# A change to a kernel

A Trainium2 kernel in raw Bass. Each change is traced through the code before it is run; then its result is given, and at the end why.

## The inputs

From the reference program:

~~~python
D_MODEL = 1024
BATCH = 1
SEQ = 512
DEPTH = 2
GRID_W = 64
CTX_LEN = 256
N_EVEN = (DEPTH + 1) // 2
N_ODD = DEPTH // 2
EPS = 1e-6
ML_HEADS = 4
ML_DK = 64
ML_DV = 128
ML_CHUNK = 64
SC_WIDTH = D_MODEL // 2
CONV_K = 3
HYB_SIZES = (ML_HEADS * ML_DK, ML_HEADS * ML_DK, ML_HEADS * ML_DV, ML_HEADS * ML_DV, 4 * ML_HEADS, SC_WIDTH, SC_WIDTH, SC_WIDTH)
HYB_IN = sum(HYB_SIZES)
HYB_OUT = ML_HEADS * ML_DV + SC_WIDTH
ATT_HEADS = 16
KV_HEADS = 4
HEAD_DIM = 64
ATT_IN = (ATT_HEADS + 2 * KV_HEADS) * HEAD_DIM
Q_BLOCK = 128
ROPE_THETA = 10000.0
MLP_HIDDEN = 4 * D_MODEL
MEM_LEN = 256
ROPE_THETA_2 = 500000.0
MLA_HEADS = 8
MLA_NOPE = 64
MLA_ROPE = 32
MLA_V = 64
MLA_Q_LORA = 384
MLA_KV_LORA = 256
DIFF_HEADS = 8
DIFF_D = 64
DIFF_ROT = DIFF_D // 4
MEM_HEADS = 4
MEM_HD = 128
N_BRANCH = 3
D_FF = 4 * D_MODEL
DEEPNORM_ALPHA = (2 * DEPTH) ** 0.25
DEEPNORM_BETA = (8 * DEPTH) ** -0.25
LN_EPS = 1e-5
MLA_OUT = MLA_HEADS * MLA_V
DIFF_QK = DIFF_HEADS * 2 * DIFF_D
def setup_inputs(seed=0):
    out = dict(first_inputs(seed))
    for name, value in second_inputs(seed + 1).items():
        if name != "x":
            out[name + "_2"] = value
    return out
def setup_inputs(seed=0):
    import zlib
    import numpy as np
    out = dict(_drawn_inputs(seed))
    spreads = {}
    factors = {'mlstm_norm_g': 5.931,
     'q_norm_g': 8.0,
     'k_norm_g': 8.0,
     'b_gate_2': 8.0,
     'mla_q_norm_2': 8.0,
     'mla_kv_norm_2': 8.0,
     'mla_w_uq_2': 3.527,
     'diff_lambda_2': 5.394,
     'diff_subln_2': 8.0}
    for name, (base, spread) in spreads.items():
        noise = np.random.default_rng([zlib.crc32(name.encode()), seed]).standard_normal(out[name].shape)
        drawn = base * np.exp(spread * noise) if base else spread * noise
        out[name] = __import__('jax').numpy.asarray(drawn.astype(out[name].dtype))
    for name, factor in factors.items():
        out[name] = (out[name] * factor).astype(out[name].dtype)
    return out
~~~

## The kernel

This version passes the check below. Parts that the changes do not touch are left out, as marked.

~~~python
from contextlib import ExitStack, contextmanager
import concourse.bass as bass
from concourse import mybir
F32, F32R, I32 = mybir.dt.float32, mybir.dt.float32r, mybir.dt.int32
ACT, ALU, AXX = mybir.ActivationFunctionType, mybir.AluOpType, mybir.AxisListType.X
P = 128
D, KT = 1024, 8
CTX, SEQ = 256, 512
TOK = CTX + SEQ
HALF = TOK // 2
X0 = CTX
EPS, LN_EPS = 1e-6, 1e-5
# ... lines 13 to 18 stand in the diff
PARTS = ((0, CTX, 1), (X0, SEQ, 0))
class Count:
    def __init__(self, credit=0):
        self.base, self.k = credit, 0
    def next(self, n=1):
        self.k += n
        return self.base + self.k
class Tiles:
    def __init__(self, done, entered, free=None):
        self.done, self.entered, self.free = done, entered, free
        self.at, self.count, self.uses = 0, Count(), [Count() for _ in range(4)]
    def take(self, pe):
        b = self.at % 4
        self.at += 1
        pe.wait_ge(self.free[b], self.uses[b].next())
        return b
    def look(self, eng):
        b = self.at % 4
        self.at += 1
        eng.wait_ge(self.done, self.count.next())
        return b
    def skip(self, n=1):
        self.at += n
        self.count.next(n)
@contextmanager
def repeat(eng, trips, tiles, n_tiles, counts=(), chain=None):
    shape = ((1, n_tiles),) if isinstance(n_tiles, int) else n_tiles
    if tiles.free is None:
        pairs = [(tiles.count, sum(t * n for t, n in shape))]
    else:
        pairs = [(tiles.uses[b], sum(t * ((n - b + 3) // 4) for t, n in shape)) for b in range(4)]
    pairs += list(counts)
    if chain:
        pairs.append((chain[1], chain[2]))
    starts = [(c.base, c.k) for c, _ in pairs]
    tiles.at = 0
    eng.sem_inc(tiles.entered, 1)
    with eng.Fori(0, trips) as i:
        for (c, s), (b, k) in zip(pairs, starts):
            c.base, c.k = b + k + i * s, 0
        yield i
        if chain:
            eng.wait_ge(chain[0], chain[1].base + chain[1].k)
            assert chain[1].k < chain[2], chain[1].k
            eng.sem_inc(chain[0], chain[2] - chain[1].k)
            chain[1].k = chain[2]
        for c, s in pairs:
            assert c.k == s, (c.k, s, [x is c for x, _ in pairs].index(True), len(pairs))
    tiles.at = 0
    for (c, s), (b, k) in zip(pairs, starts):
        c.base, c.k = b, k + trips * s
def build(nc, a, out, n_blocks, extra, stop=99):
    with ExitStack() as ctx:
        def sb(name, shape, dt=F32):
            return ctx.enter_context(nc.sbuf_tensor(name, shape, dt))
        def sem(name):
            return ctx.enter_context(nc.semaphore(name))
        psum = ctx.enter_context(nc.psum_tensor("psum", [P, 8, 512], F32))
        X = sb("X", [P, KT, TOK])
        Hh, Hl = sb("Hh", [P, KT, TOK], F32R), sb("Hl", [P, KT, TOK], F32R)
        Gh, Gl = sb("Gh", [P, KT, TOK], F32R), sb("Gl", [P, KT, TOK], F32R)
        raw = sb("raw", [P, 2, WORDS])
        Wh, Wl = sb("Wh", [P, 2, WORDS], F32R), sb("Wl", [P, 2, WORDS], F32R)
        M = sb("M", [P, 4096])
        hand = sb("hand", [P, 2, 512])
        Ph, Pl = sb("Ph", [P, 2, 512], F32R), sb("Pl", [P, 2, 512], F32R)
        Qh, Ql = sb("Qh", [P, 512], F32R), sb("Ql", [P, 512], F32R)
        Kh, Kl = sb("Kh", [P, TOK], F32R), sb("Kl", [P, TOK], F32R)
        Vh, Vl = sb("Vh", [P, 6, P], F32R), sb("Vl", [P, 6, P], F32R)
        diag = sb("diag", [P, 4, P], F32R)
        S0, S1 = sb("S0", [P, 512]), sb("S1", [P, 512])
        tab = sb("tab", [P, 4 * SEQ])
        const = sb("const", [P, CONST_COLS])
        ident, ones, bones, rot0, rot1, rot2 = (const[:, i * P:(i + 1) * P] for i in range(6))
        onesr = sb("onesr", [P, P], F32R)
        vec = sb("vec", [P, NVEC])
        lvec = sb("lvec", [P, NLVEC])
        mod = sb("mod", [P, 12, KT, 2])
        sc = sb("sc", [P, 64])
        acol = sb("acol", [P, 2, 6, 4])
        D32 = tab[:, 1280:1536].rearrange("p (d t) -> p d t", d=2)
# ... lines 100 to 106 stand in the diff
        bank_free = [sem(f"bank_free{b}") for b in range(4)]
        acc_done, acc_free = sem("acc_done"), sem("acc_free")
        handed, hand_free = sem("handed"), sem("hand_free")
# ... lines 110 to 126 stand in the diff
            sp.wait_ge(x_final, 1)
            sp.dma_start(out.rearrange("(k p) t -> p k t", p=P), X[:, :, X0:TOK]).then_inc(stored, 16)
            sp.wait_ge(stored, 16)
        @block.gpsimd
        def _(pool):
            pool.sem_inc(w_low, 2)
            with pool.Fori(0, n_blocks // 2) as i:
                for s in range(2):
                    pool.wait_ge(w_high, 2 * i + s + 1)
                    pool.tensor_tensor(Wl[:, s], raw[:, s], Wh[:, s].bitcast(F32), ALU.subtract).then_inc(w_low, 1)
# ... lines 137 to 145 left out
    for name, width in items:
# ... lines 147 to 149 left out
NVEC, NLVEC = VEC[None], LVEC[None]
# ... lines 151 to 157 left out
SECOND_READY = 13 + 4 * 14 + 1 + 4 * 28 + 1 + 2 * 8 + 1 + 1 + 2 + 8 + 4 * 8 + 2
SECOND_TILES = ((1, 10), (4, 24), (1, 16), (4, 44), (1, 16), (2, 18), (1, 26), (4, 16), (1, 2))
# ... lines 160 to 164 left out
def act_program(nc, block, v, n_blocks, extra, stop):
    X, M, hand, raw, Wh, psum, vec, lvec, sc, tab = (v[n] for n in ("X", "M", "hand", "raw", "Wh", "psum", "vec", "lvec", "sc", "tab"))
    S0, S1, D32 = v["S0"], v["S1"], v["D32"]
    handed, hand_free, a_chain, for_act = v["handed"], v["hand_free"], v["a_chain"], v["for_act"]
    @block.scalar
    def _(act):
# ... lines 171 to 176 stand in the diff
            act.wait_ge(v["w_landed"][s], landed[s].next(16))
            act.activation(Wh[:, s], raw[:, s], ACT.Copy).then_inc(v["w_high"], 1)
        def give(src, func, n, p=slice(0, P), pieces=None, **kw):
            s = slots[0] % 2
            slots[0] += 1
            act.wait_ge(hand_free, given.next())
            if pieces is None:
                pieces = ((slice(0, n), src, kw),)
            for cols, one, k in pieces:
                last = act.activation(hand[p, s, cols], one, func, **k)
# ... lines 187 to 195 stand in the diff
                b = tiles.look(act)
            next_weights()
            return b
        def norm(segs, mean=False):
            if mean:
                from_bank(tiles.look(act), segs[0][1], ACT.Copy, scale=1.0 / D)
            act.wait_ge(for_act, wants.next())
# ... lines 203 to 207 left out
        def mlp(segs):
            n = len(segs)
            with loop(4, 16 * n, 16, 8 * n, 0):
                for m in range(KT):
                    bs = [tiles.look(act) for _ in segs]
                    next_weights()
                    for b, (t0, w) in zip(bs, segs):
# ... lines 215 to 236 stand in the diff
        if stop < 2:
            return last_weights()
        used(2)
        for d in range(2):
            act.wait_ge(for_act, wants.next())
            act.activation(tab[0:4, 0:TOK], tab[0:4, 0:TOK], ACT.Exp, scale=-1.0).then_inc(a_chain, 1)
            act.wait_ge(a_chain, own.next())
            give(tab[0:4, 0:512], ACT.Ln, 512, slice(0, 4), bias=sc[0:4, 62:63])
            give(tab[0:4, 512:TOK], ACT.Ln, TOK - 512, slice(0, 4), bias=sc[0:4, 62:63])
            act.wait_ge(for_act, wants.next())
            act.activation(M[0:4, (2 + d) * TOK:(3 + d) * TOK], tab[0:4, 0:TOK], ACT.Exp, scale=-1.0).then_inc(v["rows_done"], 1)
            tiles.skip(1)
        for h in range(ML_HEADS):
            used(2)
            used(2)
            for group, n in ((0, CTX), (1, SEQ)):
                tiles.skip(2)
                for kt, dirs in ML_KEYS[group]:
                    act.wait_ge(for_act, wants.next())
                    for d in dirs:
# ... lines 257 to 261 left out
                        else:
                            pieces = [(slice(dg, dg + P), D32[:, j], bias)]
                            rest = (dg + P, hi) if d == "f" else (lo, dg)
                            if rest[0] < rest[1]:
# ... lines 266 to 271 stand in the diff
                tiles.skip(2)
            for _ in range(2):
# ... lines 274 to 287 left out
            return last_weights()
# ... lines 289 to 295 stand in the diff
            tiles.skip(1)
            used()
            for qt in range(2):
                used()
# ... lines 300 to 306 stand in the diff
            return last_weights()
        norm(X_SEGS)
# ... lines 309 to 311 left out
        act.wait_ge(for_act, wants.next())
        act.dma_start(M[:, 0:512].bitcast(I32), v["a"]["pos"]).then_inc(v["layer_loaded"], 16)
        for j in range(2):
            for t in (2 * j + 1, 2 * j):
                act.wait_ge(for_act, wants.next())
                act.activation(tab[:, t * 512:(t + 1) * 512], S0[:], ACT.Sin).then_inc(v["sines"], 1)
        act.wait_ge(for_act, wants.next())
# ... lines 319 to 331 stand in the diff
            bs = []
            for j in range(2 if paired else 1):
                b = used()
                from_bank(b, SEQ, ACT.Sigmoid, bias=lvec[:, LVEC["b_gate"] + i * KT + m + j:LVEC["b_gate"] + i * KT + m + j + 1])
            used(2 if paired else 1)
    b = tiles.look(act)
    for j in range(2):
        give(psum[:, b, j:j + 1], ACT.Exp, 1)
    for _ in range(6):
        used()
# ... lines 342 to 354 stand in the diff
            used()
# ... lines 356 to 370 stand in the diff
    norm(X_SEGS, mean=True)
    mlp(X_SEGS)
    norm(X_SEGS, mean=True)
def pe_program(nc, block, v, n_blocks, stop):
    Hh, Hl, Gh, Gl, Wh, Wl = (v[n] for n in ("Hh", "Hl", "Gh", "Gl", "Wh", "Wl"))
    Ph, Pl, Qh, Ql, Kh, Kl, Vh, Vl = (v[n] for n in ("Ph", "Pl", "Qh", "Ql", "Kh", "Kl", "Vh", "Vl"))
    psum, S0, S1, M, tab, diag, onesr = (v[n] for n in ("psum", "S0", "S1", "M", "tab", "diag", "onesr"))
    ones, bones, ident, rot0, rot1, rot2 = (v[n] for n in ("ones", "bones", "ident", "rot0", "rot1", "rot2"))
    @block.tensor
    def _(pe):
        tiles = Tiles(v["tile_done"], v["loops_entered"], v["bank_free"])
        n_block, low, ready, acc = [0], Count(2), Count(), Count()
        p_slot = [0]
        def weights(width=P):
            s = n_block[0] % 2
            n_block[0] += 1
            pe.wait_ge(v["w_low"], low.next())
            return tuple(w[:, s].rearrange("p (k m) -> p k m", m=width) for w in (Wh, Wl))
        def loop(trips, n_tiles, n_blocks, n_ready, n_acc=0):
            return repeat(pe, trips, tiles, n_tiles, [(low, n_blocks), (ready, n_ready), (acc, n_acc)])
        def wait_ready(n=1):
            pe.wait_ge(v["for_pe"], ready.next(n))
        def mm3(dst, a, b, first, last):
            pe.matmul(dst, a[0], b[0], start=first, stop=False)
            pe.matmul(dst, a[0], b[1], start=False, stop=False)
            return pe.matmul(dst, a[1], b[0], start=False, stop=last)
        def project(w, cols, act, t0, n, per_k=None, ks=range(KT), m=P):
            b = tiles.take(pe)
            for k in ks:
                if per_k:
                    wait_ready(per_k)
                mm = mm3(psum[0:m, b, 0:n], (w[0][:, k, cols], w[1][:, k, cols]),
                         (act[0][:, k, t0:t0 + n], act[1][:, k, t0:t0 + n]), k == ks[0], k == ks[-1])
            mm.then_inc(v["tile_done"], 1)
        def project_tokens(w, cols, act_tile, token_tiles, ks=range(KT)):
# ... lines 406 to 411 left out
            mm.then_inc(v["tile_done"], 1)
        def exact(dst_rows, n, lhsT, rhs):
            b = tiles.take(pe)
            pe.matmul(psum[0:dst_rows, b, 0:n], lhsT, rhs, start=True, stop=True).then_inc(v["tile_done"], 1)
# ... lines 416 to 423 left out
        def mlp(segs):
            n = len(segs)
            with loop(4, 16 * n, 16, KT * n):
# ... lines 427 to 430 left out
                for m in range(KT):
                    w = weights()
                    for j, (t0, width) in enumerate(segs):
# ... lines 434 to 440 stand in the diff
                    b = tiles.take(pe)
# ... lines 442 to 475 stand in the diff
        if stop < 2:
# ... lines 477 to 481 left out
        for d in range(2):
            wait_ready()
            b = tiles.take(pe)
            for tt in range(6):
                mm = pe.matmul(psum[:, b, 4 * tt:4 * tt + 4], v["arow"][0:4, tt * P:(tt + 1) * P], ident[0:4, 0:4], start=True, stop=True)
            mm.then_inc(v["tile_done"], 1)
        pe.wait_ge(v["rows_done"], 2)
        for h in range(ML_HEADS):
# ... lines 490 to 497 left out
            for group, g0, n in ((0, 0, CTX), (1, X0, SEQ)):
# ... lines 499 to 504 left out
                pe.wait_ge(v["acc_free"], acc.next())
                def values(kt, d, count):
# ... lines 507 to 515 left out
                    pe.matmul(psum[:, 6 + j, c], onesr[:], Pl[:, s, c], start=False, stop=last).then_inc(v["acc_done"], 1)
                left = {d: sum(d in dirs for _, dirs in steps) for d in "fb"}
                for kt, dirs in steps + ((None, ""),):
                    if kt is not None:
                        b = tiles.take(pe)
                        keys = slice(kt * P, (kt + 1) * P)
                        mm3(psum[:, b, 0:n], (Kh[0:64, keys], Kl[0:64, keys]), (q7[0][:, g0:g0 + n], q7[1][:, g0:g0 + n]),
                            True, True).then_inc(v["tile_done"], 1)
# ... lines 524 to 545 left out
        mlp(ALL_SEGS)
        if stop < 4:
# ... lines 548 to 554 stand in the diff
            wait_ready()
# ... lines 556 to 561 left out
            for qt in range(2):
# ... lines 563 to 566 left out
                wait_ready()
# ... lines 568 to 574 stand in the diff
            project(w, slice(0, P), G, X0, SEQ)
# ... lines 576 to 579 left out
        mlp(X_SEGS)
# ... lines 581 to 587 stand in the diff
            for m in range(6):
                w = weights()
# ... lines 590 to 594 left out
                exact(P, SEQ, ones, S1[:])
# ... lines 596 to 603 stand in the diff
                    ukv = tuple(x[:, s, 288:544].rearrange("p (k m) -> p k m", m=P) for x in (Wh, Wl))
                    b = tiles.take(pe)
                    for k in range(3):
                        mm = mm3(psum[0:96, b, :], (uq[0][:, k], uq[1][:, k]), cq[k], k == 0, k == 2)
                    mm.then_inc(v["tile_done"], 1)
                    b = tiles.take(pe)
                    out = psum[:, b, :].rearrange("p (a t) -> p a t", a=2)
                    for k in range(2):
                        mm = mm3(out, (ukv[0][:, k], ukv[1][:, k]), ckv[k], k == 0, k == 1)
                    mm.then_inc(v["tile_done"], 1)
                    project_tokens(ukv, slice(64, 128),
                                   lambda part, k, tt: H[part][:, 2 * k + tt // 2, (tt % 2) * P:(tt % 2 + 1) * P],
                                   range(4), range(2))
# ... lines 617 to 625 stand in the diff
                        project(w, slice(0, P), H, X0, SEQ)
                        wait_ready()
                        exact(P, SEQ, rot2, S0[:])
                    w = weights()
# ... lines 630 to 636 stand in the diff
            with loop(2, 18, 6, 2 * 4, 2):
                for _ in range(2):
# ... lines 639 to 646 left out
            branch(2, (weights, project, wait_ready), H, G, True)
# ... lines 648 to 655 left out
def branch(i, tools, H, G, paired):
    weights, project, wait_ready = tools
    wait_ready()
    for m in range(0, KT, 2 if paired else 1):
        for _ in range(2 if paired else 1):
# ... lines 661 to 667 left out
def dve_program(nc, block, v, a, out, stop):
    X, M, tab, hand, psum, S0, S1 = (v[n] for n in ("X", "M", "tab", "hand", "psum", "S0", "S1"))
    Hh, Hl, Gh, Gl, Kh, Kl, Qh, Ql, Vh, Vl, Ph, Pl = (v[n] for n in ("Hh", "Hl", "Gh", "Gl", "Kh", "Kl", "Qh", "Ql", "Vh", "Vl", "Ph", "Pl"))
    vec, lvec, mod, sc, ident, ones, diag, acol = (v[n] for n in ("vec", "lvec", "mod", "sc", "ident", "ones", "diag", "acol"))
    D32, selh, masks, arow = v["D32"], v["selh"], v["masks"], v["arow"]
    chain_sem = v["v_chain"]
    @block.vector
    def _(dve):
        tiles = Tiles(v["tile_done"], v["loops_entered"])
        chain, took, pv = Count(), Count(), Count()
        slot, p_slot = [0], [0]
        A = sc[:, 0:16]
        def do(ins):
            ins.then_inc(chain_sem, 1)
            dve.wait_ge(chain_sem, chain.next())
        def tt(dst, x, y, op):
            do(dve.tensor_tensor(dst, x, y, op))
        def ts(dst, x, s0, op0, s1=None, op1=None):
            do(dve.tensor_scalar(dst, x, s0, s1, op0, op1) if op1 else dve.tensor_scalar(dst, x, s0, None, op0))
        def stt(dst, x, s, y, op0, op1):
            do(dve.scalar_tensor_tensor(out=dst, in0=x, scalar=s, in1=y, op0=op0, op1=op1))
        def cp(dst, x):
            do(dve.tensor_copy(dst, x))
        def split(hi, lo, x):
            cp(hi, x)
            tt(lo, x, hi.bitcast(F32), ALU.subtract)
        def split_to(hi, lo, x):
            ts(hi, x, 1.0, ALU.mult)
            tt(lo, x, hi.bitcast(F32), ALU.subtract)
        def take(n, p=slice(0, P)):
            dve.wait_ge(v["handed"], took.next())
            s = slot[0] % 2
            slot[0] += 1
            return hand[p, s, 0:n]
        def give_back():
            dve.sem_inc(v["hand_free"], 1)
        def look():
            b = tiles.look(dve)
            return b
        def free(b):
            dve.sem_inc(v["bank_free"][b], 1)
        def for_pe():
            dve.sem_inc(v["for_pe"], 1)
        def for_act():
            dve.sem_inc(v["for_act"], 1)
        def loop(trips, n_tiles, n_hand, n_pv=0, links=512):
            return repeat(dve, trips, tiles, n_tiles, [(took, n_hand), (pv, n_pv)], (chain_sem, chain, links))
        def rstd_of(dst, n, p=slice(0, P)):
# ... lines 716 to 804 left out
        def probabilities(n=SEQ, lo=0, hi=SEQ, times=None):
            dve.wait_ge(v["acc_done"], pv.next())
            s = p_slot[0] % 2
            p_slot[0] += 1
            e = take(SEQ)[:, lo:hi]
            if times is not None:
                tt(e, times, e, ALU.mult)
            split(Ph[:, s, lo:hi], Pl[:, s, lo:hi], e)
            give_back()
            for_pe()
        def sums_complete():
# ... lines 816 to 840 stand in the diff
        def values(b, dst, n_tiles, width):
# ... lines 842 to 848 stand in the diff
            free(b)
        cp(v["onesr"][:], ones)
        for i, c in enumerate((EPS, LN_EPS, 1.0)):
            do(dve.memset(sc[:, 60 + i:61 + i], c))
# ... lines 853 to 862 stand in the diff
                ts(mod[:, i, m, :], psum[:, b, 0:2], vec[:, bass.ds(i * 8 + at, 1)], ALU.add)
                free(b)
        def finish():
            dve.sem_inc(v["x_final"], 1)
# ... lines 867 to 872 stand in the diff
        t0, f = tab[0:4, 0:TOK], tab[0:4, TOK:2 * TOK]
# ... lines 874 to 909 left out
        for h in range(ML_HEADS):
# ... lines 911 to 922 left out
            for group, g0, n in ((0, 0, CTX), (1, X0, SEQ)):
# ... lines 924 to 956 left out
                dve.sem_inc(v["acc_free"], 1)
# ... lines 958 to 1004 left out
        for_act()
# ... lines 1006 to 1012 stand in the diff
                cp(k32[:, t0_:t0_ + n], psum[:, b, 0:n])
# ... lines 1014 to 1030 left out
            for qt in range(2):
# ... lines 1032 to 1041 left out
                free(b)
                tt(S0[:], S0[:], cosA, ALU.mult)
# ... lines 1044 to 1052 stand in the diff
            return finish()
        rms(X_SEGS, 1, 1, T0, T1)
# ... lines 1055 to 1078 left out
        for k in range(KT):
            half = M[:, k * CTX:(k + 1) * CTX]
# ... lines 1081 to 1087 stand in the diff
                tt(sc[0:64, 16 + j:17 + j], lvec[0:64, lam + 2 * j:lam + 2 * j + 1], lvec[0:64, lam + 2 * j + 1:lam + 2 * j + 2], ALU.mult)
            for_pe()
            b = look()
            neg_lam, gain = sc[:, 18:19], sc[:, 19:20]
# ... lines 1092 to 1128 left out
            for t in range(5):
# ... lines 1130 to 1133 left out
                else:
                    j = 2 * (t - 3)
# ... lines 1136 to 1142 stand in the diff
                    free(b)
                    for_pe()
# ... lines 1145 to 1148 left out
                    rotate_rope_rows()
# ... lines 1150 to 1156 stand in the diff
                for m in range(0, KT, step):
                    gates = [look() for _ in range(step)]
                    for j in range(step):
                        b = look()
                        dst = M[:, (m + j) * SEQ:(m + j + 1) * SEQ]
                        if n == 0:
                            tt(dst, psum[:, b, :], take(SEQ), ALU.mult)
                        else:
                            tt(S0[:], psum[:, b, :], take(SEQ), ALU.mult)
                            tt(dst, dst, S0[:], ALU.add)
                        give_back()
# ... lines 1168 to 1174 stand in the diff
                        cp(S0[:], psum[:, b, :])
                        free(b)
# ... lines 1177 to 1181 left out
                        tt(S0[:], S0[:], S1[:], ALU.add)
                        split(hi, lo, S0[:])
# ... lines 1184 to 1197 stand in the diff
                    stt(S0[:], S0[:], gain, S1[:], ALU.mult, ALU.mult)
                    split_to(Gh[:, 2 * i + e, X0:TOK], Gl[:, 2 * i + e, X0:TOK], S0[:])
            branch(1, False)
            with loop(2, 18, 4, 4) as i:
                for e in range(2):
# ... lines 1203 to 1206 left out
                    split(Kh[:, 0:CTX], Kl[:, 0:CTX], psum[:, b, 0:CTX])
                    free(b)
# ... lines 1209 to 1214 stand in the diff
                    split_to(Gh[:, 2 * i + e, X0:TOK], Gl[:, 2 * i + e, X0:TOK], S1[:])
            branch(2, True)
# ... lines 1217 to 1227 left out
            dve.sem_inc(v["layer_used"], 1)
# ... lines 1229 to 1232 left out
def weight_blocks(w):
    import numpy as np
    def block(m, cols, rows=slice(None), width=P):
        part = m[rows, cols:cols + width]
        return part.reshape(-1, P, width).transpose(1, 0, 2).reshape(P, -1)
    def joined(*cols):
        return block(np.concatenate(cols, axis=1), 0)
    def padded(x):
        return np.concatenate([x, np.zeros((x.shape[0], WORDS - x.shape[1]), x.dtype)], axis=1)
    def mlp(w1, w2):
        for q in range(4):
            for m in range(KT):
# ... lines 1245 to 1253 stand in the diff
        gates[:, 32 * kind:32 * kind + 4] = hyb[:, 1536 + 4 * kind:1540 + 4 * kind]
    yield block(gates, 0)
# ... lines 1256 to 1268 left out
        val = att[:, 1280 + 64 * g:1344 + 64 * g]
# ... lines 1270 to 1308 left out
    const = np.zeros((P, 6, P), np.float32)
# ... lines 1310 to 1318 left out
    masks = np.zeros((P, 2, P), np.float32)
# ... lines 1320 to 1326 left out
    axial = np.concatenate([np.cos(angle), np.sin(angle) * sign], axis=1).astype(np.float32)
# ... lines 1328 to 1337 left out
def kernel(**inputs):
# ... lines 1339 to 1342 left out
    const, masks, axial, inv2, sign2, lam0 = shape_constants()
    f32 = np.float32
    vec = np.zeros((P, NVEC), f32)
# ... lines 1346 to 1354 left out
    lvec = np.zeros((2, P, NLVEC), f32)
    for l in range(2):
        for name, x in (("b_gate", columns(w["b_gate_2"][l])), ("mla_q", columns(w["mla_q_norm_2"][l])),
# ... lines 1358 to 1360 left out
                        ("lam", w["diff_lambda_2"][l].T)):
# ... lines 1362 to 1373 stand in the diff
    }
# ... lines 1375 to 1381 left out
~~~

## The check

Each version is built for the chip and then run in the instruction-level simulator with its race detector on. The run must end, and the outputs must be finite and agree with the reference within bounds. A version can fail by a data race, a semaphore race, a deadlock, NaN or inf, wrong values, a read of memory that it has not written, or a refusal by the build. The simulator fills memory that was never written with NaN and refuses most reads of bytes that still belong to an earlier tile.

## Change 1, to the kernel above

~~~diff
--- before.py
+++ after.py
@@ -13,6 +13,7 @@
 ML_HEADS, ML_DV = 4, 128
 ALPHA = (2 * 2) ** 0.25
 CONST_COLS = 6 * P
+ADA_BLOCKS = 2 * 6 * KT
 WORDS = 1024
 ALL_SEGS = ((0, HALF), (HALF, HALF))
 X_SEGS = ((X0, SEQ),)
@@ -100,7 +101,6 @@
         selh = tab[:, 1536:1664]
         masks = M[:, 3072:3328].rearrange("p (d t) -> p d t", d=2)
         arow = M[:, 3328:4096]
-        silr = sb("silr", [P, 2, KT, 2], F32R)
         w_landed = [sem("w_landed0"), sem("w_landed1")]
         w_high, w_low = sem("w_high"), sem("w_low")
         tile_done = sem("tile_done")
@@ -110,17 +110,32 @@
         v_chain, a_chain = sem("v_chain"), sem("a_chain")
         for_pe, for_act = sem("for_pe"), sem("for_act")
         loaded, layer_loaded, table_free, stored = sem("loaded"), sem("layer_loaded"), sem("table_free"), sem("stored")
+        masks_loaded = sem("masks_loaded")
+        ada_landed = [sem(f"ada_landed{s}") for s in range(4)]
         x_final, loops_entered = sem("x_final"), sem("loops_entered")
         layer_used, rows_done, sines = sem("layer_used"), sem("rows_done"), sem("sines")
         block = ctx.enter_context(nc.Block())
         names = dict(locals())
         @block.sync
         def _(sp):
-            for dst, src in ((const[:], a["const"]), (vec[:], a["vec"]),
-                             (M[:, 3072:3328], a["masks"]), (X[:, :, 0:CTX], a["ctxT"].rearrange("(k p) t -> p k t", p=P)),
+            def load_ada(slot, n):
+                sp.dma_start(M[:, slot * WORDS:(slot + 1) * WORDS], a["ada"][n, :, :]).then_inc(ada_landed[slot], 16)
+            sp.dma_start(const[:], a["const"]).then_inc(loaded, 16)
+            sp.dma_start(vec[:], a["vec"]).then_inc(loaded, 16)
+            for s in range(4):
+                load_ada(s, s)
+            for dst, src in ((X[:, :, 0:CTX], a["ctxT"].rearrange("(k p) t -> p k t", p=P)),
                              (X[:, :, X0:TOK], a["xT"].rearrange("(k p) t -> p k t", p=P))):
                 sp.dma_start(dst, src).then_inc(loaded, 16)
-            with sp.Fori(0, n_blocks // 2) as i:
+            for s in range(2):
+                sp.dma_start(raw[:, s], a["wstream"][s, :, :]).then_inc(w_landed[s], 16)
+            with sp.Fori(1, ADA_BLOCKS // 4) as i:
+                for s in range(4):
+                    sp.wait_ge(tile_done, 4 * i + s - 3)
+                    load_ada(s, 4 * i + s)
+            sp.wait_ge(tile_done, ADA_BLOCKS)
+            sp.dma_start(M[:, 3072:3328], a["masks"]).then_inc(masks_loaded, 16)
+            with sp.Fori(1, n_blocks // 2) as i:
                 for s in range(2):
                     sp.wait_ge(w_low, 2 * i + s + 1)
                     sp.dma_start(raw[:, s], a["wstream"][2 * i + s, :, :]).then_inc(w_landed[s], 16)
@@ -171,6 +186,7 @@
         tiles = Tiles(v["tile_done"], v["loops_entered"])
         blocks, landed = [0], [Count(), Count()]
         slots, given, wants, own = [0], Count(), Count(), Count()
+        p_slot, pv = [0], Count()
         def next_weights():
             s = blocks[0] % 2
             blocks[0] += 1
@@ -187,9 +203,9 @@
             last.then_inc(handed, 1)
         def from_bank(b, n, func, p=slice(0, P), **kw):
             give(psum[p, b, 0:n], func, n, p, **kw)
-        def loop(trips, n_tiles, n_blocks, n_hand, n_wants):
-            assert n_blocks % 2 == 0 and n_hand % 2 == 0
-            counts = [(landed[0], 8 * n_blocks), (landed[1], 8 * n_blocks), (given, n_hand), (wants, n_wants)]
+        def loop(trips, n_tiles, n_blocks, n_hand, n_wants, n_pv=0):
+            assert n_blocks % 2 == 0 and (n_hand + n_pv) % 2 == 0
+            counts = [(landed[0], 8 * n_blocks), (landed[1], 8 * n_blocks), (given, n_hand), (wants, n_wants), (pv, n_pv)]
             return repeat(act, trips, tiles, n_tiles, counts)
         def used(n=1):
             for _ in range(n):
@@ -215,22 +231,31 @@
                         from_bank(b, w, ACT.Relu)
                 for m in range(KT):
                     used(n)
-        def attend(nk, n_score, keys_per, scale):
+        def attend(nk, keys_per, scale):
             tiles.skip(4 * keys_per)
             for kt in range(nk):
-                from_bank(tiles.look(act), SEQ, ACT.Exp, scale=scale)
+                b = tiles.look(act)
+                act.wait_ge(v["acc_done"], pv.next())
+                s, ps = slots[0] % 2, p_slot[0] % 2
+                slots[0] += 1
+                p_slot[0] += 1
+                act.activation(v["Ph"][:, ps], psum[:, b, :], ACT.Exp, scale=scale)
+                act.activation(hand[:, s], psum[:, b, :], ACT.Exp, scale=scale).then_inc(handed, 1)
+        def sums(*copies):
+            act.wait_ge(v["acc_done"], pv.base + (pv.k + 2))
+            for dst, src in copies:
+                last = act.activation(S0[dst, :], src, ACT.Copy)
+            last.then_inc(handed, 1)
         def last_weights():
             if extra:
                 act.wait_ge(v["w_low"], n_blocks - extra + 1)
                 next_weights()
-        act.wait_ge(v["loaded"], 80)
+        act.wait_ge(v["loaded"], 64)
         act.sem_inc(hand_free, 2)
+        give(vec[:, 0:16], ACT.Sigmoid, 16)
         next_weights()
         next_weights()
-        give(vec[:, 0:16], ACT.Sigmoid, 16)
-        with loop(12, 8, 8, 0, 0):
-            for m in range(8):
-                used()
+        tiles.skip(ADA_BLOCKS)
         if stop < 1:
             return last_weights()
         norm(ALL_SEGS)
@@ -266,6 +291,7 @@
                                 pieces.append((slice(*rest), S[:, rest[0]:rest[1]], bias))
                         give(None, ACT.Exp, 0, pieces=pieces)
                     tiles.skip(1)
+                    pv.next(len(dirs))
                 act.wait_ge(for_act, wants.next())
                 for j in range(2):
                     give(psum[:, 6 + j, 0:n], ACT.Abs, n)
@@ -289,7 +315,7 @@
         norm(ALL_SEGS)
         act.wait_ge(for_act, wants.next())
         act.dma_start(M[:, 0:1024], v["a"]["axial"]).then_inc(v["layer_loaded"], 16)
-        with loop(4, 68, 4, 28, 0):
+        with loop(4, 68, 4, 4, 0, 24):
             used(2)
             for _ in range(2):
                 from_bank(tiles.look(act), HALF, ACT.Sqrt, scale=1.0 / 64, bias=sc[:, 60:61])
@@ -300,7 +326,8 @@
                 from_bank(tiles.look(act), SEQ, ACT.Sqrt, scale=1.0 / 64, bias=sc[:, 60:61])
                 tiles.skip(1)
                 for _ in range(2):
-                    attend(6, SEQ, 2, 64 ** -0.5)
+                    attend(6, 2, 64 ** -0.5)
+                sums((slice(0, 64), psum[64:128, 4, :]), (slice(64, 128), psum[64:128, 5, :]))
         for m in range(KT):
             used()
         if stop < 5:
@@ -319,13 +346,13 @@
         act.dma_start(M[:, 0:2048].rearrange("p (k t) -> p k t", t=CTX),
                       v["a"]["memT"].rearrange("(k p) t -> p k t", p=P)).then_inc(v["layer_loaded"], 16)
         act.wait_ge(v["layer_loaded"], 48)
-        with loop(2, SECOND_TILES, 162, 192, 2) as l:
+        with loop(2, SECOND_TILES, 162, 192 - 104, 2, 104) as l:
             act.wait_ge(v["layer_used"], 1 + l)
             act.dma_start(lvec[:], v["a"]["lvec"][l, :, :]).then_inc(v["layer_loaded"], 16)
             act.wait_ge(v["layer_loaded"], 64 + 16 * l)
-            second_act(act, v, tiles, used, give, from_bank, loop, norm, mlp, attend, wants, next_weights)
+            second_act(act, v, tiles, used, give, from_bank, loop, norm, mlp, attend, sums)
         last_weights()
-def second_act(act, v, tiles, used, give, from_bank, loop, norm, mlp, attend, wants, next_weights):
+def second_act(act, v, tiles, used, give, from_bank, loop, norm, mlp, attend, sums):
     lvec, sc, psum = v["lvec"], v["sc"], v["psum"]
     def branch(i, paired):
         for m in range(0, KT, 2 if paired else 1):
@@ -342,13 +369,14 @@
     tiles.skip(1)
     for n in (384, 256):
         from_bank(tiles.look(act), SEQ, ACT.Sqrt, scale=1.0 / n, bias=sc[:, 60:61])
-    with loop(4, 24, 2, 8, 0):
+    with loop(4, 24, 2, 0, 0, 8):
         for _ in range(2):
             used(3)
             tiles.skip(1)
-            attend(4, SEQ, 1, 96 ** -0.5)
+            attend(4, 1, 96 ** -0.5)
+        sums((slice(0, 64), psum[64:128, 4, :]), (slice(64, 128), psum[64:128, 5, :]))
     branch(0, True)
-    with loop(4, 44, 6, 18, 0):
+    with loop(4, 44, 6, 2, 0, 16):
         for _ in range(2):
             used()
             tiles.skip(1)
@@ -356,15 +384,16 @@
             tiles.skip(1)
             used()
             for c in range(2):
-                attend(4, SEQ, 1, 64 ** -0.5)
+                attend(4, 1, 64 ** -0.5)
+            sums((slice(0, 64), psum[0:64, 5, :]), (slice(64, 128), psum[64:128, 7, :]))
             from_bank(tiles.look(act), SEQ, ACT.Sqrt, scale=1.0 / 128, bias=sc[:, 61:62])
     branch(1, False)
-    with loop(2, 18, 6, 4, 0):
+    with loop(2, 18, 6, 0, 0, 4):
         for _ in range(2):
             used()
             used()
             used()
-            attend(2, SEQ, 1, 128 ** -0.5)
+            attend(2, 1, 128 ** -0.5)
     branch(2, True)
     for m in range(KT):
         used()
@@ -434,7 +463,7 @@
                         if m == 0 and j == 0:
                             wait_ready(KT * n)
                         project(w, slice(0, P), G, t0, width)
-        def attend(rows, nk, keys_per, accs, krows=None):
+        def attend(rows, nk, keys_per, accs, wait_acc=True):
             width = nk * P // keys_per
             for qb in range(4):
                 for c in range(keys_per):
@@ -442,34 +471,43 @@
                     pe.matmul(psum[:, b, 0:width], Qh[rows, qb * P:(qb + 1) * P], Kh[rows, c * width:(c + 1) * width],
                               start=True, stop=True).then_inc(v["tile_done"], 1)
             wait_ready()
-            for kt in range(nk + 1):
-                if kt < nk:
-                    b = tiles.take(pe)
-                    keys = slice(kt * P, (kt + 1) * P)
-                    mm3(psum[:, b, :], (Kh[rows, keys], Kl[rows, keys]), (Qh[rows, :], Ql[rows, :]), True, False)
-                    pe.matmul(psum[:, b, :], onesr[:], diag[:].rearrange("p b q -> p (b q)"), start=False,
-                              stop=True).then_inc(v["tile_done"], 1)
-                if kt > 0:
-                    wait_ready()
-                    if kt == 1:
-                        pe.wait_ge(v["acc_free"], acc.next())
-                    s = p_slot[0] % 2
-                    p_slot[0] += 1
-                    first, last = kt == 1, kt == nk
-                    mm = mm3(psum[:, accs[0], :], (Vh[:, kt - 1, :], Vl[:, kt - 1, :]), (Ph[:, s], Pl[:, s]), first, last)
-                    if len(accs) == 2:
-                        pe.matmul(psum[:, accs[1], :], onesr[:], Ph[:, s], start=first, stop=False)
-                        mm = pe.matmul(psum[:, accs[1], :], onesr[:], Pl[:, s], start=False, stop=last)
-                    mm.then_inc(v["acc_done"], 1)
+            def scores(kt):
+                b = tiles.take(pe)
+                keys = slice(kt * P, (kt + 1) * P)
+                mm3(psum[:, b, :], (Kh[rows, keys], Kl[rows, keys]), (Qh[rows, :], Ql[rows, :]), True, False)
+                pe.matmul(psum[:, b, :], onesr[:], diag[:].rearrange("p b q -> p (b q)"), start=False,
+                          stop=True).then_inc(v["tile_done"], 1)
+            for kt in range(min(2, nk)):
+                scores(kt)
+            for kt in range(nk):
+                if kt + 2 < nk:
+                    scores(kt + 2)
+                wait_ready()
+                if kt == 0 and wait_acc:
+                    pe.wait_ge(v["acc_free"], acc.next())
+                s = p_slot[0] % 2
+                p_slot[0] += 1
+                first, last = kt == 0, kt == nk - 1
+                val = [x[:, kt, :] for x in (Vh, Vl)]
+                mm = mm3(psum[:, accs[0], :], val, (Ph[:, s], Pl[:, s]), first, last)
+                if len(accs) == 2:
+                    pe.matmul(psum[:, accs[1], :], onesr[:], Ph[:, s], start=first, stop=False)
+                    mm = pe.matmul(psum[:, accs[1], :], onesr[:], Pl[:, s], start=False, stop=last)
+                mm.then_inc(v["acc_done"], 1)
         def h_tokens(part, k, tt):
             return H[part][:, k, tt * P:(tt + 1) * P]
-        pe.wait_ge(v["loaded"], 80)
+        pe.wait_ge(v["loaded"], 64)
         wait_ready()
-        sil = (v["silr"][:, 0], v["silr"][:, 1])
-        with loop(12, 8, 8, 0):
+        silu = v["sc"][:, 0:16].rearrange("p (k c) -> p k c", c=2)
+        landed = [Count() for _ in range(4)]
+        with repeat(pe, ADA_BLOCKS // 8, tiles, 8, [(c, 32) for c in landed]):
             for m in range(8):
-                w = weights()
-                project(w, slice(0, P), sil, 0, 2)
+                pe.wait_ge(v["ada_landed"][m % 4], landed[m % 4].next(16))
+                w = M[:, m % 4 * WORDS:(m % 4 + 1) * WORDS].rearrange("p (k m) -> p k m", m=P)
+                b = tiles.take(pe)
+                for k in range(KT):
+                    mm = pe.matmul(psum[:, b, 0:2], w[:, k, :], silu[:, k, :], start=k == 0, stop=k == KT - 1)
+                mm.then_inc(v["tile_done"], 1)
         if stop < 1:
             return
         stats(ALL_SEGS)
@@ -548,7 +586,7 @@
             return
         stats(ALL_SEGS)
         wait_ready(2 * KT)
-        with loop(4, 68, 4, 36, 4):
+        with loop(4, 68, 4, 36, 2):
             w = weights()
             for t0, n in ALL_SEGS:
                 project(w, slice(0, P), H, t0, n)
@@ -568,7 +606,7 @@
                 exact(P, SEQ, rot0, S0[:])
                 wait_ready()
                 for a in range(2):
-                    attend(slice(64 * a, 64 * a + 64), 6, 2, (4,))
+                    attend(slice(64 * a, 64 * a + 64), 6, 2, (4 + a,), a == 0)
         wait_ready()
         for m in range(KT):
             w = weights()
@@ -581,7 +619,7 @@
         if stop < 6:
             return
         wait_ready()
-        with loop(2, SECOND_TILES, 162, SECOND_READY, 8 + 16 + 4):
+        with loop(2, SECOND_TILES, 162, SECOND_READY, 4 + 8 + 4):
             wait_ready()
             exact(P, 2, ones[0:64, :], v["sc"][0:64, 16:18])
             wait_ready(KT)
@@ -596,8 +634,8 @@
             wait_ready()
             cq = [tuple(g[:, 4 + t, X0:TOK] for g in G) for t in range(3)]
             ckv = [tuple(h[:, 2 * t:2 * t + 2, 0:CTX] for h in H) for t in range(2)]
-            with loop(4, 24, 2, 2 * 7, 2):
-                for _ in range(2):
+            with loop(4, 24, 2, 2 * 7, 1):
+                for e in range(2):
                     w = weights()
                     s = (n_block[0] - 1) % 2
                     uq = tuple(x[:, s, 0:288].rearrange("p (k m) -> p k m", m=96) for x in (Wh, Wl))
@@ -617,9 +655,9 @@
                     wait_ready()
                     exact(96, SEQ, rot1[0:96, 0:96], S0[0:96, :])
                     wait_ready()
-                    attend(slice(0, 96), 4, 1, (4,))
+                    attend(slice(0, 96), 4, 1, (4 + e,), e == 0)
             branch(0, (weights, project, wait_ready), H, G, True)
-            with loop(4, 44, 6, 2 * 14, 4):
+            with loop(4, 44, 6, 2 * 14, 2):
                 for _ in range(2):
                     for _ in range(2):
                         w = weights()
@@ -630,7 +668,7 @@
                     project_tokens(w, slice(0, P), lambda part, k, tt: H[part][:, k, X0 + tt * P:X0 + (tt + 1) * P], range(4))
                     wait_ready()
                     for c in range(2):
-                        attend(slice(64 * c, 64 * c + 64), 4, 1, (4 + 2 * c, 5 + 2 * c))
+                        attend(slice(64 * c, 64 * c + 64), 4, 1, (4 + 2 * c, 5 + 2 * c), wait_acc=c == 0)
                     wait_ready()
                     exact(P, SEQ, ones, S1[:])
             branch(1, (weights, project, wait_ready), H, G, False)
@@ -816,25 +854,42 @@
             dve.wait_ge(v["acc_done"], pv.base + (pv.k + 2))
         def attend(nk, keys_per):
             width = nk * P // keys_per
-            for qb in range(4):
-                for c in range(keys_per):
-                    b = look()
-                    do(dve.tensor_reduce(sc[:, 20 + 2 * qb + c:21 + 2 * qb + c], psum[:, b, 0:width], AXX, ALU.max))
-                    free(b)
-                if keys_per == 2:
-                    tt(sc[:, 20 + 2 * qb:21 + 2 * qb], sc[:, 20 + 2 * qb:21 + 2 * qb], sc[:, 21 + 2 * qb:22 + 2 * qb], ALU.max)
-                ts(diag[:, qb, :], ident, sc[:, 20 + 2 * qb:21 + 2 * qb], ALU.mult, -1.0, ALU.mult)
-            for_pe()
+            open_bank = None
+            for i in range(4 * keys_per):
+                b = look()
+                dve.tensor_reduce(sc[:, 20 + i:21 + i], psum[:, b, 0:width], AXX, ALU.max).then_inc(chain_sem, 1)
+                chain.next()
+                if open_bank is not None:
+                    dve.wait_ge(chain_sem, chain.base + (chain.k - 1))
+                    free(open_bank)
+                open_bank = b
+            dve.wait_ge(chain_sem, chain.base + chain.k)
+            free(open_bank)
+            maxima = sc[:, 20:24]
+            if keys_per == 2:
+                both = sc[:, 20:28].rearrange("p (b c) -> p b c", c=2)
+                maxima = sc[:, 28:32]
+                tt(maxima, both[:, :, 0], both[:, :, 1], ALU.max)
+            dve.scalar_tensor_tensor(out=diag[:], in0=ident.unsqueeze(1).broadcast_to([P, 4, P]), scalar=-1.0,
+                                     in1=maxima.unsqueeze(2).broadcast_to([P, 4, P]), op0=ALU.mult,
+                                     op1=ALU.mult).then_inc(v["for_pe"], 1)
             for kt in range(nk):
                 tiles.skip(1)
-                probabilities()
+                pv.next()
+                s = p_slot[0] % 2
+                p_slot[0] += 1
+                e = take(SEQ)
                 free((tiles.at - 1) % 4)
-            sums_complete()
-        def head_of_64(tile, r):
-            do(dve.reciprocal(S0[0:64, :], psum[64:128, 4, :]))
-            tt(S1[r:r + 64, :], psum[0:64, 4, :], S0[0:64, :], ALU.mult)
+                dve.tensor_tensor(Pl[:, s], e, Ph[:, s].bitcast(F32), ALU.subtract).then_inc(v["for_pe"], 1)
+        def reciprocal_sums():
+            dve.wait_ge(v["handed"], took.next())
+            do(dve.reciprocal(S0[:], S0[:]))
+        def heads_of_64(tile):
+            reciprocal_sums()
+            tt(S1[0:64, :], psum[0:64, 4, :], S0[0:64, :], ALU.mult)
+            tt(S1[64:128, :], psum[0:64, 5, :], S0[64:128, :], ALU.mult)
             dve.sem_inc(v["acc_free"], 1)
-            split_to(Gh[r:r + 64, tile, X0:TOK], Gl[r:r + 64, tile, X0:TOK], S1[r:r + 64, :])
+            split_to(Gh[:, tile, X0:TOK], Gl[:, tile, X0:TOK], S1[:])
         def ones_in_v():
             do(dve.memset(Vh[:, :, 64:128].bitcast(F32), 1.0))
             do(dve.memset(Vl[:, :, 64:128].bitcast(F32), 0.0))
@@ -842,7 +897,7 @@
             split(Vh[:, dst:dst + n_tiles, 0:width], Vl[:, dst:dst + n_tiles, 0:width],
                   psum[:, b, 0:n_tiles * width].rearrange("p (a d) -> p a d", d=width))
             free(b)
-        dve.wait_ge(v["loaded"], 80)
+        dve.wait_ge(v["loaded"], 64)
         dve.sem_inc(v["acc_done"], 2)
         dve.sem_inc(v["acc_free"], 1)
         for b in range(4):
@@ -853,10 +908,8 @@
         sg = take(16)
         tt(sc[:, 0:16], vec[:, 0:16], sg, ALU.mult)
         give_back()
-        silr = v["silr"]
-        split(silr[:, 0].rearrange("p k c -> p (k c)"), silr[:, 1].rearrange("p k c -> p (k c)"), sc[:, 0:16])
         for_pe()
-        with loop(12, 8, 0, links=16) as i:
+        with loop(ADA_BLOCKS // 8, 8, 0, links=16) as i:
             for m in range(8):
                 b = look()
                 at = VEC["ada_b"] + m
@@ -867,6 +920,7 @@
         if stop < 1:
             return finish()
         T0, T1 = tab[:, 0:512], tab[:, 512:1024]
+        dve.wait_ge(v["masks_loaded"], 16)
         rms(ALL_SEGS, 0, 0, T0, T1)
         if stop < 2:
             return finish()
@@ -1006,7 +1060,7 @@
         dve.wait_ge(v["layer_loaded"], 16)
         cosA, sinA = M[:, 0:SEQ], M[:, SEQ:2 * SEQ]
         ones_in_v()
-        with loop(4, 68, 28, 24) as g:
+        with loop(4, 68, 30, 24) as g:
             k32, k2 = tab[:, 0:TOK], tab[:, TOK:2 * TOK]
             for t0_, n in ALL_SEGS:
                 b = look()
@@ -1044,9 +1098,9 @@
                 tt(S0[:], S0[:], S1[:], ALU.add)
                 split(Qh[:], Ql[:], S0[:])
                 for_pe()
-                for r in range(2):
-                    attend(6, 2)
-                    head_of_64(2 * g + qt, 64 * r)
+                attend(6, 2)
+                attend(6, 2)
+                heads_of_64(2 * g + qt)
         for_pe()
         add_gated(X_SEGS, 6 + 2)
         if stop < 5:
@@ -1081,7 +1135,7 @@
             split(Gh[:, k, 0:CTX], Gl[:, k, 0:CTX], half)
         for_pe()
         dve.sem_inc(v["layer_used"], 1)
-        with loop(2, SECOND_TILES, 192, 8 * 4 + 16 * 4 + 4 * 2, links=8192) as l:
+        with loop(2, SECOND_TILES, 192 + 4 + 8, 8 * 4 + 16 * 4 + 4 * 2, links=8192) as l:
             dve.wait_ge(v["layer_loaded"], 64 + 16 * l)
             lam = LVEC["lam"]
             for j in range(2):
@@ -1136,7 +1190,7 @@
                     split(Hh[:, j:j + 2, 0:CTX], Hl[:, j:j + 2, 0:CTX], latent[t].rearrange("p (a t) -> p a t", a=2))
             ones_in_v()
             for_pe()
-            with loop(4, 24, 8, 8) as i:
+            with loop(4, 24, 9, 8) as i:
                 for e in range(2):
                     b = look()
                     cp(S0[0:96, :], psum[0:96, b, :])
@@ -1150,7 +1204,7 @@
                     split(Qh[0:96, :], Ql[0:96, :], S0[0:96, :])
                     for_pe()
                     attend(4, 1)
-                    head_of_64(i, 64 * e)
+                heads_of_64(i)
             def branch(n, paired):
                 for_pe()
                 step = 2 if paired else 1
@@ -1168,7 +1222,7 @@
                         free(b)
                         free(gates[j])
             branch(0, True)
-            with loop(4, 44, 18, 16) as i:
+            with loop(4, 44, 20, 16) as i:
                 for e in range(2):
                     for hi, lo in ((Qh[:], Ql[:]), (Kh[:, 0:SEQ], Kl[:, 0:SEQ])):
                         b = look()
@@ -1184,14 +1238,17 @@
                     values(look(), 0, 4, P)
                     for_pe()
                     attend(4, 1)
+                    attend(4, 1)
+                    reciprocal_sums()
+                    ts(S0[64:128, :], S0[64:128, :], neg_lam[64:128, :], ALU.mult)
+                    for r in (0, 64):
+                        rows = slice(r, r + 64)
+                        tt(S1[rows, :], psum[rows, 4, :], S0[0:64, :], ALU.mult)
+                    for r in (0, 64):
+                        rows = slice(r, r + 64)
+                        tt(hand[rows, slot[0] % 2, :], psum[rows, 6, :], S0[64:128, :], ALU.mult)
                     dve.sem_inc(v["acc_free"], 1)
-                    attend(4, 1)
-                    do(dve.reciprocal(S0[:], psum[:, 5, :]))
-                    tt(S0[:], psum[:, 4, :], S0[:], ALU.mult)
-                    do(dve.reciprocal(S1[:], psum[:, 7, :]))
-                    tt(S1[:], psum[:, 6, :], S1[:], ALU.mult)
-                    dve.sem_inc(v["acc_free"], 1)
-                    stt(S0[:], S1[:], neg_lam, S0[:], ALU.mult, ALU.add)
+                    tt(S0[:], S1[:], hand[:, slot[0] % 2, :], ALU.add)
                     tt(S1[:], S0[:], S0[:], ALU.mult)
                     for_pe()
                     bank_rstd(S1[:], SEQ)
@@ -1209,6 +1266,7 @@
                     values(look(), 0, 2, P)
                     for_pe()
                     attend(2, 1)
+                    sums_complete()
                     do(dve.reciprocal(S0[:], psum[:, 5, :]))
                     tt(S1[:], psum[:, 4, :], S0[:], ALU.mult)
                     dve.sem_inc(v["acc_free"], 1)
@@ -1245,9 +1303,6 @@
                 yield block(w1, q * D + m * P)
             for m in range(KT):
                 yield block(w2, m * P, slice(q * D, (q + 1) * D))
-    for layer in range(2):
-        for m in range(6 * KT):
-            yield block(w["ada_w"][layer], m * P)
     hyb = w["hyb_w_in"][0]
     gates = np.zeros((D, P), hyb.dtype)
     for kind in range(4):
@@ -1362,12 +1417,13 @@
             put(LVEC, lvec[l], name, x)
         lvec[l, :, LVEC["lam0"]] = lam0[l]
         lvec[l, :, LVEC["lam1"]] = 1.0 - lam0[l]
+    ada = w["ada_w"].reshape(2, KT, P, 6 * KT, P).transpose(0, 3, 2, 1, 4).reshape(ADA_BLOCKS, P, WORDS)
     blocks = list(weight_blocks(w))
     blocks = blocks[:USED_BLOCKS]
     extra = len(blocks) % 2
     blocks += [blocks[-1]] * (2 + extra)
     arrays = {
-        "wstream": np.stack(blocks), "const": const, "masks": masks, "axial": axial, "vec": vec, "lvec": lvec,
+        "wstream": np.stack(blocks), "ada": np.ascontiguousarray(ada), "const": const, "masks": masks, "axial": axial, "vec": vec, "lvec": lvec,
         "xT": np.ascontiguousarray(w["x"][0].T), "ctxT": np.ascontiguousarray(w["ctx"][0].T),
         "memT": np.ascontiguousarray(w["mem_2"][0].T),
         "pos": np.ascontiguousarray(np.broadcast_to(w["positions_2"].astype(np.int32), (P, SEQ))),
~~~

### Trace

1. Hunks in order.
- `ADA_BLOCKS` = 96.
- `silr` removed. New semaphores `masks_loaded` and `ada_landed[0..3]`.
- SP loads the ada blocks into four M slots, then masks, and peels the first two `raw` loads.
- ACT gains `p_slot` and `pv`. `attend` writes `Ph` and `hand`, and `sums` writes S0. The ada loop becomes `tiles.skip(96)`.
- ACT loop counts change; `second_act` gets new arguments.
- PE `attend` runs scores ahead; fp32 ada matmuls; new `acc` counts and banks 4+a, 4+e.
- DVE `attend` has pipelined maxima, one `diag` instruction, and only the `Pl` subtraction.
- `heads_of_64`, `reciprocal_sums` and the differential combine are rewritten.
- Host: ada leaves `wstream` and becomes its own array.

2. Startup. Four DMAs increment `loaded`, and each reader waits for 64, the full total. Slots 0..3 receive ada blocks 0..3. For i=1, s=0 SP waits `tile_done >= 1`, which is block 0 finished, before block 4 overwrites slot 0. For i=12, s=2, block 50 waits for 47 tiles, so block 46 is done. For i=23, s=3, block 95 waits for 92, so block 91 is done. Only one DMA per `ada_landed` semaphore is in flight.

3. PE trip i waits each slot for 32i+16 and then 32i+32, matching the declared `(c, 32)`. Twelve trips of eight tiles make 96. `silu` is `sc[:, 0:16]`, written by `tt` before `for_pe()`. `project` no longer serves here; the fp32 operands are SBUF and the output is `psum[:, b, 0:2]`, one bank. The host transpose (layer, k, p, m, c) to (layer, m, p, k, c) gives word k*128+c on partition p, which is the view PE takes.

4. Could masks overwrite ada data, or be overwritten? They go to M[3072:3328], inside slot 3, after `tile_done >= 96`. DVE waits `masks_loaded` for 16 before the first `rms`, and the printed ACT writes to M follow `for_act`. Closed.

5. Weight stream. Old trip i=0 waited `w_low` 1 and 2, met by the initial increment of 2; it is now peeled with both `raw` slots empty. For i=1 the waits are 3 and 4, so blocks 0 and 1 have been read. ACT preloads two blocks and then `tiles.skip(96)`; 96 mod 4 is 0, so bank numbering agrees. ACT misses one `loops_entered` increment, but every printed use of it is an increment.

6. Counts.
- Attention trip: gives 2+2=4, exps 2*2*6=24, DVE takes 28+2 sums=30.
- MLA: 8 exps and one sum = 9.
- Differential: 16 exps, 2 square roots, 2 sums = 20; ACT gives 2.
- Memory: 4.
- Outer pv: 32+64+8=104. Outer takes: 192+4+8. Both match.
- PE `acc`: 2, 1, 2, 2 per trip; outer 4+8+4. DVE increments `acc_free` just as often. Slot parities per body are 28, 8, 18 and 4, all even.

In the mLSTM part `pv.next(len(dirs))` follows one exponential per direction. Four unrolled heads keep `p_slot` parity even, so ACT starting at 0 agrees with DVE and PE.

7. Does ACT overwrite `Ph` or `hand` early? `acc_done` starts with credit 2, so the wait for k proves PV k-2 finished. PV k-2 waited for the `Pl` subtraction that read `hand`. When a square root shifts slot parity, the slot may belong to step k-1. In the differential and first attention parts, however, that square root's statistics tile is fed by DVE after all earlier takes, and `sums` waited for `pv.k + 2`. Closed.

8. The opposite direction: `give` waits only `hand_free`, which no longer counts exps. The next square root needs a tile behind `wait_ready`, and `branch` begins with `wait_ready()`; DVE signals these after its takes and after `sums` or `sums_complete()`. The differential scratch `hand[rows, slot[0] % 2, :]` is read by `tt(S0...)` before `for_pe()` releases the tile behind the next square root. The earlier unchained `Pl` read of that slot is ordered through PE, `acc_done` and `handed`. No collision.

9. Two activations, one increment: `handed` rides on the `hand` exponential after `Ph`. The Trainium skill makes ScalarE a strict FIFO and says engine-attached updates fire on completion, so the first activation precedes it. `give` with several pieces has that same form.

10. PE run-ahead, nk=6. Order: scores 0,1,2, P0, PV0, score 3, P1, PV1, and so on to P5, PV5. Exp 2 waits for PV0, which needs exp 0 and its subtraction. At most three scores are open before a bank is freed, and there are four banks. For nk=2 only scores 0 and 1 precede the PVs. Ready counts stay 1+nk per call. No cycle.

11. MLA drops the per-head sum wait. Does DVE rewrite `Vh`, `Kh` or `Qh` for e=1 while PV of e=0 reads them? DVE first does `b = look()` for the next projection, which PE issues after those PVs. The TensorE skill page says matmuls start and complete in program order, so that `tile_done` covers the reads. Bank 5 for e=1 needs no second wait, since `heads_of_64` frees both banks after reading both. Closed.

12. DVE maxima. Reduces write separate columns 20+i. Bank i-1 is freed after `chain.k - 1`, and the last after `chain.k`. With keys_per 2, columns 20..27 pair into 28..31; with 1, 20..23 serve directly. Whether omitted lines keep values in 28..31 is not shown; printed constants sit at 0..19 and 60..62. `diag` is ident*(-1)*max, equal to the old form, and both SBUF inputs start at partition 0. The next attend rewrites `diag` only after the last exp, hence after its scores.

13. Sums. In MLA and attention, V columns 64..127 are ones, so psum[64:128] of banks 4 and 5 hold the denominators; S0 halves pair with S1 halves correctly. In the differential part bank 5 and 7 rows are identical across partitions, so S0[0:64] and S0[64:128] hold both reciprocals. `neg_lam[64:128]` comes from a P-row matmul. Products take one PSUM and one SBUF input, so no two SBUF inputs differ in quadrant. PE has finished its S0 reads before `sums` writes, because `acc_done` comes later in PE order. DVE reads banks 4 and 5 (in the differential part 4 and 6) after `handed`, so ACT is out of banks 4 to 7, and `acc_free` follows.

14. Names. `second_act` no longer uses `wants` or `next_weights`, and its printed body has none. Both `silr` reads are gone. The blocks slice cannot fail by being too long. `a["ada"]` depends on an omitted declaration of `arrays`.

15. No fault survives. The riskiest new access is the MLA rewrite of `Vh` for e=1, closed by `b = look()` behind in-order matmuls. Residual risk lies in omitted lines (sc columns 28..31) and the broadcast operand form. The forecast is a pass.

Verdict before the run: it passes the check (chance of passing: 80 in 100).

### Result

The version passed the check.

## Why change 1 passed

A near version deadlocked:

~~~text
DeadlockException: Deadlock detected!
simulate(): machine quiescent with 6 timeline(s) still parked — deadlock:
  The program has branches, so an instruction said to be still to come may never run.
  Core 0: ACT is stuck at I-158 (EventSemaphore, just before kernel.py:192): loaded (Sem117) is 64 and must be >= 80. Everything found on this core that adds to it has run; SP I-59 (DMACopy, kernel.py:129) is the last in program order.
  Core 0: PE is stuck at I-2628 (EventSemaphore): loaded (Sem117) is 64 and must be >= 80. Everything found on this core that adds to it has run; SP I-59 (DMACopy, kernel.py:129) is the last in program order.
[cut]
~~~

From that version to this one:

~~~diff
--- before.py
+++ after.py
@@ -128,4 +128,6 @@
                              (X[:, :, X0:TOK], a["xT"].rearrange("(k p) t -> p k t", p=P))):
                 sp.dma_start(dst, src).then_inc(loaded, 16)
+            for s in range(2):
+                sp.dma_start(raw[:, s], a["wstream"][s, :, :]).then_inc(w_landed[s], 16)
             with sp.Fori(1, ADA_BLOCKS // 4) as i:
                 for s in range(4):
@@ -134,5 +136,5 @@
             sp.wait_ge(tile_done, ADA_BLOCKS)
             sp.dma_start(M[:, 3072:3328], a["masks"]).then_inc(masks_loaded, 16)
-            with sp.Fori(0, n_blocks // 2) as i:
+            with sp.Fori(1, n_blocks // 2) as i:
                 for s in range(2):
                     sp.wait_ge(w_low, 2 * i + s + 1)
@@ -249,9 +251,9 @@
                 act.wait_ge(v["w_low"], n_blocks - extra + 1)
                 next_weights()
-        act.wait_ge(v["loaded"], 80)
+        act.wait_ge(v["loaded"], 64)
         act.sem_inc(hand_free, 2)
+        give(vec[:, 0:16], ACT.Sigmoid, 16)
         next_weights()
         next_weights()
-        give(vec[:, 0:16], ACT.Sigmoid, 16)
         tiles.skip(ADA_BLOCKS)
         if stop < 1:
@@ -495,5 +497,5 @@
         def h_tokens(part, k, tt):
             return H[part][:, k, tt * P:(tt + 1) * P]
-        pe.wait_ge(v["loaded"], 80)
+        pe.wait_ge(v["loaded"], 64)
         wait_ready()
         silu = v["sc"][:, 0:16].rearrange("p (k c) -> p k c", c=2)
@@ -896,5 +898,5 @@
                   psum[:, b, 0:n_tiles * width].rearrange("p (a d) -> p a d", d=width))
             free(b)
-        dve.wait_ge(v["loaded"], 80)
+        dve.wait_ge(v["loaded"], 64)
         dve.sem_inc(v["acc_done"], 2)
         dve.sem_inc(v["acc_free"], 1)
~~~

The startup handshake is where this change could most easily have stopped. The masks load leaves the group of DMAs that increment `loaded`. Four remain: `const`, `vec`, `ctxT` and `xT`, each `.then_inc(loaded, 16)`, so the semaphore can reach only 64. The rule comes from the code and the message: a wait must not ask for more than all the increments that can run before it.

This version keeps that in ACT, PE and DVE with `wait_ge(v["loaded"], 64)`. The near version still asked for 80 in all three. Its message says so for ACT and PE: "loaded (Sem117) is 64 and must be >= 80. Everything found on this core that adds to it has run". With PE stopped there, no ada tile is finished, so SP's waits on `tile_done` in the ada loop cannot be met either.

The near version also left the first two `raw` loads after `sp.wait_ge(tile_done, ADA_BLOCKS)`, while ACT called `next_weights()` twice before `give(vec[:, 0:16], ACT.Sigmoid, 16)`. The sigmoid feeds `silu`, which PE needs for those 96 tiles, so with the count alone corrected a second cycle would likely remain (not run). The early `raw` loads, or the sigmoid placed first, break it.

On a chip. No chip run of this version is shown, and a pass in the simulator leaves that open.

The trace in hindsight. Step 2 decided it: "Four DMAs increment `loaded`, and each reader waits for 64" is the line the near version lacked. Step 5 covers the `raw` loads but does not say that the sigmoid before `next_weights()` also guards the start.

One step is false. Step 8: "`give` waits only `hand_free`, which no longer counts exps" is untrue for the mLSTM part, where `give(None, ACT.Exp, 0, pieces=pieces)` still counts and `probabilities` still calls `give_back()`; it holds for `attend` alone.

The pass settles, for the simulator, the doubts about `sc` columns 28..31, the broadcast operands of `diag` and the declaration of `arrays`. Steps 4, 8, 12 and 14 rested partly on left-out lines.

To carry over. When a change takes a DMA out of a group that shares one semaphore, recount the increments against every engine's wait, and trace whether a load moved behind a compute wait feeds something that compute needs first.
